# A change to a kernel

A Trainium2 kernel in Tile. Each change is traced through the code before it is run; then its result is given, and at the end why.

## The inputs

From the reference program:

~~~python
D_MODEL = 1024
BATCH = 1
SEQ = 256
DEPTH = 1
CONV_DIM = 512
CONV_GROUPS = 8
CONV_K = 3
HGRN_HEADS = 4
HGRN_DK = 128
HGRN_DV = 128
HGRN_FDIM = HGRN_HEADS * HGRN_DK
HGRN_VDIM = HGRN_HEADS * HGRN_DV
CHUNK = 32
N_BRANCH = 2
IN_COL_SIZES = (CONV_DIM, CONV_DIM, CONV_DIM,
                HGRN_FDIM, HGRN_FDIM, HGRN_FDIM, HGRN_VDIM, HGRN_VDIM,
                D_MODEL, D_MODEL)
IN_COLS = 3 * CONV_DIM + 3 * HGRN_FDIM + 2 * HGRN_VDIM + N_BRANCH * D_MODEL
N_EXPERTS = 32
TOP_K = 4
D_FF = D_MODEL
SWIGLU_ALPHA = 1.702
SWIGLU_LIMIT = 7.0
MOE_BLOCK = 256
DN_ALPHA = (2.0 * DEPTH) ** 0.25
DN_BETA = (8.0 * DEPTH) ** -0.25
LN_EPS = 1e-5
RMS_EPS = 1e-6
kernel_name = "hybrid_conv_hgrn2_moe_deepnorm_encoder"
_drawn_inputs = setup_inputs
def setup_inputs(seed: int = 0) -> dict:
    key = jax.random.key(seed)
    ks = jax.random.split(key, 20)
    f32 = jnp.float32
    def nrm(k, shape, s):
        return jax.random.normal(k, shape, f32) * s
    return {
        "x": nrm(ks[0], (BATCH, SEQ, D_MODEL), 1.0),
        "w_in": nrm(ks[1], (DEPTH, D_MODEL, IN_COLS), D_MODEL ** -0.5),
        "conv_w": nrm(ks[2], (DEPTH, CONV_K, CONV_DIM), CONV_K ** -0.5),
        "p_a": nrm(ks[3], (DEPTH, CONV_DIM, D_MODEL), CONV_DIM ** -0.5),
        "hgrn_lb_logits": nrm(ks[4], (2, DEPTH + 1, HGRN_FDIM), 0.3),
        "hgrn_norm_w": 1.0 + nrm(ks[5], (DEPTH, HGRN_VDIM), 0.02),
        "p_b": nrm(ks[6], (DEPTH, HGRN_VDIM, D_MODEL), HGRN_VDIM ** -0.5),
        "w_o": nrm(ks[7], (DEPTH, D_MODEL, D_MODEL), D_MODEL ** -0.5 * DN_BETA),
        "ln1_g": 1.0 + nrm(ks[8], (DEPTH, D_MODEL), 0.02),
        "ln1_b": nrm(ks[9], (DEPTH, D_MODEL), 0.02),
        "w_router": nrm(ks[10], (DEPTH, D_MODEL, N_EXPERTS), D_MODEL ** -0.5),
        "b_router": nrm(ks[11], (DEPTH, N_EXPERTS), 0.01),
        "w1": nrm(ks[12], (DEPTH, N_EXPERTS, D_MODEL, 2 * D_FF), D_MODEL ** -0.5),
        "b1": nrm(ks[13], (DEPTH, N_EXPERTS, 2 * D_FF), 0.01),
        "w2": nrm(ks[14], (DEPTH, N_EXPERTS, D_FF, D_MODEL), D_FF ** -0.5 * DN_BETA),
        "b2": nrm(ks[15], (DEPTH, N_EXPERTS, D_MODEL), 0.01),
        "ln2_g": 1.0 + nrm(ks[16], (DEPTH, D_MODEL), 0.02),
        "ln2_b": nrm(ks[17], (DEPTH, D_MODEL), 0.02),
    }
def setup_inputs(seed=0):
    import zlib
    import numpy as np
    out = dict(_drawn_inputs(seed))
    spreads = {}
    factors = {'hgrn_lb_logits': 5.659,
     'hgrn_norm_w': 8.0,
     'b_router': 3.28,
     'b1': 8.0,
     'b2': 8.0,
     'ln2_g': 2.857,
     'ln2_b': 2.874}
    for name, (base, spread) in spreads.items():
        noise = np.random.default_rng([zlib.crc32(name.encode()), seed]).standard_normal(out[name].shape)
        drawn = base * np.exp(spread * noise) if base else spread * noise
        out[name] = __import__('jax').numpy.asarray(drawn.astype(out[name].dtype))
    for name, factor in factors.items():
        out[name] = (out[name] * factor).astype(out[name].dtype)
    return out
~~~

## The kernel

This version passes the check below. Parts that the changes do not touch are left out, as marked.

~~~python
from contextlib import ExitStack
import concourse.bass as bass
import concourse.tile as tile
from concourse import mybir
from concourse._compat import with_exitstack
from concourse.bass import ds
from concourse.masks import make_identity
F32 = mybir.dt.float32
BF16 = mybir.dt.bfloat16
I32 = mybir.dt.int32
U32 = mybir.dt.uint32
F32R = mybir.dt.float32r
AF = mybir.ActivationFunctionType
OP = mybir.AluOpType
AX = mybir.AxisListType
P = 128
T = 256
NT = T // P
DM = 1024
NK = DM // P
NH = 4
CH = 32
NCH = T // CH
NE = 32
TOPK = 4
DFF = 1024
CAP = 64
OFF = 1024.0
NA, NB, NC_, ND = 4, 9, 4, 4
DN_ALPHA = 2.0 ** 0.25
LIMIT = 7.0
SW_ALPHA = 1.702
LN_EPS = 1e-5
RMS_EPS = 1e-6
@with_exitstack
def encoder(ctx: ExitStack, tc: tile.TileContext, x, w_in, conv_w, p_a, lbl, norm_w, p_b, w_o, ln1_g, ln1_b,
# ... lines 37 to 42 left out
    mm = nc.tensor.matmul
    H2 = 2 * P
    const = ctx.enter_context(tc.tile_pool(name="const", bufs=1))
    psum = ctx.enter_context(tc.tile_pool(name="psum", bufs=4, space=bass.MemoryType.PSUM))
    chunks_a = ctx.enter_context(tc.tile_pool(name="chunks_a", bufs=NA, side="right"))
    mix_ctx = ExitStack()
    m1 = mix_ctx.enter_context(tc.tile_pool(name="operands", bufs=1))
    sp = mix_ctx.enter_context(tc.tile_pool(name="split", bufs=3))
    m2_ctx = ExitStack()
    mp = m2_ctx.enter_context(tc.tile_pool(name="mixer", bufs=1))
    rt = ctx.enter_context(tc.tile_pool(name="routing", bufs=1, side="right"))
    chunks_b = ctx.enter_context(tc.tile_pool(name="chunks_b", bufs=NB, side="right"))
    chunks_c = ctx.enter_context(tc.tile_pool(name="chunks_c", bufs=NC_, side="right"))
    def bank(tag, name):
        return psum.tile([P, 512], F32, name=name, tag=tag)
    def rows_chunk(src, k, pool=chunks_a, cuts=1):
        ck = pool.tile([P, 2048], F32, name="ck")
        if k == 1:
            nc.sync.dma_start(ck, src)
            return ck
        v, src = ck.rearrange("p (k f) -> p k f", k=k), src.rearrange("(k p) f -> p k f", p=P)
        for i in range(cuts):
            ks = slice(i * k // cuts, (i + 1) * k // cuts)
            nc.sync.dma_start(v[:, ks], src[:, ks])
        return v
    xs = const.tile([P, NT, DM], F32, name="xs")
    nc.sync.dma_start(xs[:, 0, :], x[0:P, :])
    nc.sync.dma_start(xs[:, 1, :], x[P:T, :])
    xh = m1.tile([P, NK, T], F32R, name="xh", tag="xh")
    xl = m1.tile([P, NK, T], F32R, name="xl", tag="xl")
    yah = m1.tile([P, 4, T], F32R, name="yah", tag="yah")
    yal = m1.tile([P, 4, T], F32R, name="yal", tag="yal")
    ybh = m1.tile([P, 4, T], F32R, name="ybh", tag="ybh")
    ybl = m1.tile([P, 4, T], F32R, name="ybl", tag="ybl")
    NR = 64
    rows = mp.tile([NR, P], F32, name="rows")
    def load_rows():
        nc.sync.dma_start(rows[0:16, :], lbl.rearrange("a l (h d) -> (a l h) d", d=P))
        nc.sync.dma_start(rows[16:28, :], conv_w.rearrange("k (j d) -> (k j) d", d=P))
        nc.sync.dma_start(rows[28:32, :], norm_w.rearrange("a (h d) -> (a h) d", d=P))
        nc.sync.dma_start(rows[32:40, :], ln1_g.rearrange("a (k d) -> (a k) d", d=P))
        nc.sync.dma_start(rows[40:48, :], ln1_b.rearrange("a (k d) -> (a k) d", d=P))
        nc.sync.dma_start(rows[48:56, :], ln2_g.rearrange("a (k d) -> (a k) d", d=P))
        nc.sync.dma_start(rows[56:64, :], ln2_b.rearrange("a (k d) -> (a k) d", d=P))
    ident = const.tile([P, P], F32, name="ident")
    make_identity(nc, ident)
    mhalf = const.tile([P, 2], F32, name="mhalf")
    nc.vector.memset(mhalf, -0.5)
    seg = mp.tile([P, 2 * T], F32, name="seg")
    nc.vector.memset(seg, 1.0)
    nc.vector.memset(seg.rearrange("p (c t) -> p c t", t=CH)[:, :, 0:1], 0.0)
    smask_f = mp.tile([P, 2, NT, CH], F32, name="smask_f")
    nc.vector.memset(smask_f, 1.0)
    for c4 in range(4):
# ... lines 97 to 101 left out
    smask = mp.tile([P, 2, NT, CH], U32, name="smask")
    nc.vector.tensor_copy(smask, smask_f)
    tri = const.tile([P, P], BF16, name="tri")
# ... lines 105 to 109 left out
    ones_sq = const.tile([P, P], BF16, name="ones_sq")
    nc.vector.memset(ones_sq, 1.0)
    iota_e = const.tile([P, NE], F32, name="iota_e")
    nc.gpsimd.iota(iota_e, pattern=[[1, NE]], base=0, channel_multiplier=0, allow_small_or_imprecise_dtypes=True)
    iota_s = const.tile([P, CAP], F32, name="iota_s")
    nc.gpsimd.iota(iota_s, pattern=[[1, CAP]], base=-int(OFF), channel_multiplier=0,
                   allow_small_or_imprecise_dtypes=True)
    ones_row = const.tile([1, P], F32, name="ones_row")
    nc.vector.memset(ones_row, 1.0)
    stack = const.tile([P, NE], F32, name="stack")
# ... lines 120 to 122 left out
    sel = const.tile([96, NE], BF16, name="sel")
    nc.vector.tensor_copy(sel, stack[0:96, :])
    cols = const.tile([P, NR], F32, name="cols")
    lg4 = cols[:, 0:16].rearrange("p (a l h) -> p a l h", a=2, l=2)
    taps = cols[:, 16:28].rearrange("p (k j) -> p k j", k=3)
    nw = cols[:, 28:32]
    g1c, b1c, g2c, b2c = cols[:, 32:40], cols[:, 40:48], cols[:, 48:56], cols[:, 56:64]
    lb = mp.tile([P, 2, NH], F32, name="lb")
    oml = mp.tile([P, 2, NH], F32, name="oml")
    def constants():
        cp = bank("b", "cp")
        nc.tensor.transpose(cp[:, 0:NR], rows, ident[0:NR, 0:NR])
        yield
        nc.vector.tensor_copy(cols, cp[:, 0:NR])
        lmax = mp.tile([P, 2, NH], F32, name="lmax")
        nc.vector.tensor_max(lmax, lg4[:, :, 0], lg4[:, :, 1])
        lex = mp.tile([P, 2, 2, NH], F32, name="lex")
        for l in range(2):
            nc.vector.tensor_sub(lex[:, :, l], lg4[:, :, l], lmax)
        nc.scalar.activation(lex, lex, AF.Exp)
        yield
        lsum = mp.tile([P, 2, NH], F32, name="lsum")
        nc.vector.tensor_add(lsum, lex[:, :, 0], lex[:, :, 1])
        nc.vector.reciprocal(lsum, lsum)
        nc.vector.tensor_mul(lb, lex[:, :, 0], lsum)
        nc.vector.tensor_scalar(oml, lb, -1.0, 1.0, op0=OP.mult, op1=OP.add)
        yield
    def mm3(dst, pairs, start, stop):
        todo = [(st[a], mv[b]) for a, b in ((0, 0), (0, 1), (1, 0)) for st, mv in pairs]
        for i, (st, mv) in enumerate(todo):
            mm(dst, st, mv, start=start and i == 0, stop=stop and i == len(todo) - 1, skip_group_check=True)
    def two_parts(hi, lo, src, eng):
        nc.scalar.copy(hi, src)
        eng.tensor_tensor(lo, src, hi, op=OP.subtract)
    assert (NB, NC_) == (9, 4)
    hold_c = [chunks_c.tile([P, 2048], F32, name="ck") for _ in range(NC_)]
    cc = hold_c[0][:, 0:512].rearrange("p (i t) -> p i t", i=2)
    z = hold_c[0][:, 512:1028].rearrange("p (i t) -> p i t", i=2)
    dgs = hold_c[0][:, 1028:1540].rearrange("p (i n e) -> p i n e", i=2, n=NT)
    qT, gwT = (hold_c[1][:, i * 1024:(i + 1) * 1024].rearrange("p (h t) -> p h t", h=NH) for i in range(2))
    sg = [hold_c[2 + q // 2][:, q % 2 * 1024:(q % 2 + 1) * 1024].rearrange("p (i n t) -> p i n t", i=2, n=2)
          for q in range(4)]
    hold = [chunks_b.tile([P, 2048], F32, name="ck") for _ in range(NB)]
    half_of = lambda n, i: hold[n][:, i * 1024:(i + 1) * 1024]
    dirs = lambda n, i: half_of(n, i).rearrange("p (d h t) -> p d h t", d=2, h=2)
    xx0, sig1, omf, qt, kt, kd, sig0, lf = [dirs(*n) for n in ((0, 0), (0, 1), (1, 0), (3, 0), (3, 1), (4, 0), (8, 0),
                                                              (8, 1))]
    sig, xxs = [sig0, sig1], [xx0, sig0]
    dec = half_of(1, 1).rearrange("p (d t) -> p d t", d=2)
    kns = half_of(4, 1).rearrange("p (i d n e) -> p i d n e", i=2, d=2, n=NT)
    vm = hold[5].rearrange("p (n h c e) -> p n h c e", n=NT, h=2, c=4)
    Ss = [hold[6 + i].rearrange("p (d c e) -> p d c e", d=2, c=NCH) for i in range(2)]
    vs = rt.tile([P, 2, NT, 2, P], F32, name="v", tag="xg")
    cfs = rt.tile([P, 2, 2, NT, CH], F32, name="cf", tag="oneh", bufs=2)
    ybs = [rt.tile([P, NT, P], F32, name="yb", tag=t, bufs=n) for t, n in (("oneh", 2), ("oh", 1))]
    nc.gpsimd.memset(vm, 0.0)
    nc.gpsimd.memset(dgs, 0.0)
    mxh = mxl = None
    op_, held = [], []
    steps, loads, loaded = [], [], []
    later, tasks, parts, last_use = [], [], {}, {}
    def add_load(load):
        loads.append(load)
        return len(loads) - 1
    def add_step(ck, view, shape, products, after=None, tiles=None):
        last_use[ck] = len(steps)
        steps.append((ck, view, shape, products, after, tiles))
    def load_on(n):
        while len(loaded) < len(loads) and (len(loaded) < NA or last_use[len(loaded) - NA] < n):
            loaded.append(loads[len(loaded)]())
    def split(n):
        ck, view, shape, _, _, tiles = steps[n]
        src = view(loaded[ck])
        if tiles:
            hi, lo = tiles()
        else:
            hi = sp.tile([P] + shape, F32R, name="hi")
            lo = sp.tile([P] + shape, F32R, name="lo")
        nc.scalar.copy(hi, src)
        (nc.gpsimd if n % 4 == 3 and n < 56 else nc.vector).tensor_tensor(lo, src, hi, op=OP.subtract)
        parts[n] = (hi, lo)
    ahead, PF = [], [26, 31, 32, 35, 36, 38, 39, 40, 42, 47, 47, 53, 58, 58]
    pools = {"a": chunks_a, "b": chunks_b, "c": chunks_c}
    ring = "b" * NB + "c" * NC_ + "a" * NA + "d" * ND
    turn = [0]
    def slot():
        turn[0] += 1
        return pools[ring[(turn[0] - 1) % len(ring)]]
    def load_w1_part(e, k):
        return rows_chunk(w1[e, k * P:(k + 1) * P, :], 1, slot())
    def load_w2_part(e, q):
        return rows_chunk(w2[e, 2 * q * P:(2 * q + 2) * P, :], 2, slot())
    def load_ahead():
        e, j = divmod(len(ahead), NK + 4)
        ahead.append(load_w1_part(e, j) if j < NK else load_w2_part(e, j - NK))
    def run(first, last):
        for n in range(first, last):
            if n + 2 < len(steps):
# ... lines 221 to 236 left out
    def project(c0, after, natural=False):
        state = {}
        def half(h):
            def products(w, i):
                if h == 0 and i == 0:
                    state["ps"] = bank("a", "pj").rearrange("p (i f) -> p i f", i=2)
                pv = state["ps"]
                s = slice(i * P, (i + 1) * P)
                if natural:
                    pairs = [((xh[:, k, s], xl[:, k, s]), (w[0][:, k - 4 * h, :], w[1][:, k - 4 * h, :]))
                             for k in range(4 * h, 4 * h + 4)]
                else:
                    pairs = [((w[0][:, k - 4 * h, s], w[1][:, k - 4 * h, s]), (xh[:, k, :], xl[:, k, :]))
                             for k in range(4 * h, 4 * h + 4)]
                mm3(pv[:, i, :], pairs, h == 0 and i == 0, h == 1)
            return products
        ck = add_load(lambda: rows_chunk(w_in[:, c0:c0 + H2], NK, cuts=2 if c0 == 1536 else 1))
# ... lines 254 to 256 left out
    def got_q(p):
        def f(ps):
            hs = slice(2 * p, 2 * p + 2)
            nc.scalar.activation(qT[:, hs, :], ps, AF.Sigmoid)
            later.append(lambda: nc.vector.tensor_mul(qT[:, hs, :], qT[:, hs, :], ps))
        return f
    def got_f(p, d):
        def f(ps):
            nc.scalar.activation(sig[p][:, d], ps, AF.Sigmoid)
        return f
    def got_i(p):
        def f(ps):
            nc.vector.tensor_copy(vs[:, p], ps.rearrange("p n (h e) -> p n h e", h=2))
        return f
    def factors(p):
        s = sig[p]
        for d in range(2):
            for h2 in range(2):
                h = 2 * p + h2
                nc.vector.tensor_scalar(s[:, d, h2], s[:, d, h2], oml[:, d, h:h + 1], lb[:, d, h:h + 1], op0=OP.mult,
                                        op1=OP.add)
        yield
        yield
        nc.scalar.activation(lf, s, AF.Ln)
        nc.gpsimd.tensor_scalar(omf, s, -1.0, 1.0, op0=OP.mult, op1=OP.add)
        yield
        yield
        lff = lf.rearrange("p d h t -> p d (h t)")
        nc.vector.tensor_tensor_scan(dec[:, 0, :], seg, lff[:, 0, :], 0.0, op0=OP.mult, op1=OP.add)
        nc.vector.tensor_tensor_scan(dec[:, 1, ::-1], seg, lff[:, 1, ::-1], 0.0, op0=OP.mult, op1=OP.add)
        yield
        yield
        p0, nchk = dec.ap[0], 2 * NCH
        b4 = dec.rearrange("p d (c t) -> p d c t", t=CH)
        bref = bass.AP(tensor=dec.tensor, offset=dec.offset + CH // 2 - 1, ap=[p0, [2 * T + 1, 2], [CH, nchk], [0, CH]])
        blast = bass.AP(tensor=dec.tensor, offset=dec.offset + CH - 1, ap=[p0, [2 * T - CH + 1, 2], [CH, nchk], [0, CH]])
        flat = lambda z: z.rearrange("p d h t -> p (d h t)")
        four = lambda z: z.rearrange("p d h (c t) -> p d (h c) t", t=CH)
        xx = xxs[p]
        nc.vector.tensor_tensor(four(xx), b4, bref, op=OP.subtract)
        nc.gpsimd.tensor_tensor(four(kd), blast, b4, op=OP.subtract)
        yield
        yield
        qb = qT[:, None, 2 * p:2 * p + 2, :].to_broadcast([P, 2, 2, T])
        nc.scalar.activation(flat(qt), flat(xx), AF.Exp)
        yield
        nc.scalar.activation(flat(kt), flat(xx), AF.Exp, scale=-1.0)
        nc.vector.tensor_mul(qt, qt, qb)
        yield
        nc.scalar.activation(flat(kd), flat(kd), AF.Exp)
        nc.vector.tensor_mul(kt, kt, omf)
        yield
        nc.scalar.activation(flat(lf), dec.rearrange("p d t -> p (d t)"), AF.Exp)
        nc.gpsimd.tensor_tensor(kd, kd, omf, op=OP.mult)
        yield
        nc.gpsimd.tensor_tensor(xx, lf, qb, op=OP.mult)
        for c4 in range(4):
            r = slice(c4 * CH, (c4 + 1) * CH)
            nc.vector.tensor_copy(vm[r, :, :, c4, :], vs[r, p])
        yield
    def head(h):
        p, h2 = h // 2, h % 2
        v, qp, eb, dg, kn, S, yb = vs[:, p], xxs[p], lf, dgs[:, h2], kns[:, h2], Ss[h2], ybs[h2]
        sc = bank("b", "sc")[:, 0:2 * NT * CH].rearrange("p (d n t) -> p d n t", d=2, n=NT)
        for d in range(2):
            for tt in range(NT):
# ... lines 323 to 332 left out
        yield
        nc.scalar.copy(kn, kv4)
        nc.vector.copy_predicated(cf, smask, sc)
        for c4 in range(4):
            r = slice(c4 * CH, (c4 + 1) * CH)
            nc.vector.tensor_add(dg[r, :, r], cf[r, 0], cf[r, 1])
        yield
        for i in range(2):
            kvp = []
            for d in range(2):
                tt = i if d == 0 else 1 - i
                kvp.append(bank("b", "kvp").rearrange("p (c e) -> p c e", c=4))
                mm(kvp[d], kn[:, d, tt, :], vm[:, tt, h2, :, :], start=True, stop=True)
            yield
            for n in range(4 * i, min(4 * i + 4, NCH - 1)):
                for d in range(2):
                    step = 1 if d == 0 else -1
                    c = (0 if d == 0 else NCH - 1) + step * n
                    if n == 0:
                        nc.vector.tensor_copy(S[:, d, c + step, :], kvp[d][:, c % 4, :])
                    else:
                        last = c * CH + (CH - 1 if d == 0 else 0)
                        nc.vector.scalar_tensor_tensor(S[:, d, c + step, :], S[:, d, c, :],
                                                       eb[:, d, h2, last:last + 1], kvp[d][:, c % 4, :], op0=OP.mult,
                                                       op1=OP.add)
            yield
        o = bank("b", "o")[:, 0:NT * P].rearrange("p (n e) -> p n e", n=NT)
        for tt in range(NT):
            mm(o[:, tt, :], dg[:, tt, :], v[:, tt, h2, :], start=True, stop=False, skip_group_check=True)
            todo = [(d, tt * 4 + c4) for d in range(2) for c4 in range(4)
                    if (d, tt * 4 + c4) not in ((0, 0), (1, NCH - 1))]
            for d, c in todo:
                c4 = c % 4
# ... lines 366 to 368 left out
        ss = mp.tile([P, NT], F32, name="ss", bufs=2)
        for tt in range(NT):
            nc.scalar.activation(yb[:, tt, :], o[:, tt, :], AF.Square, accum_out=ss[:, tt:tt + 1])
        yield
        nc.vector.tensor_scalar(ss, ss, 1.0 / P, RMS_EPS, op0=OP.mult, op1=OP.add)
        rs = mp.tile([P, NT], F32, name="rs", bufs=2)
        nc.gpsimd.tensor_tensor(rs, ss, mhalf[:, 0:NT], op=OP.pow)
        yield
        for tt in range(NT):
            nc.vector.tensor_scalar(yb[:, tt, :], o[:, tt, :], rs[:, tt:tt + 1], None, op0=OP.mult)
        yield
        tp = bank("b", "ytp")
        for tt in range(NT):
            nc.tensor.transpose(tp[:, tt * P:(tt + 1) * P], yb[:, tt, :], ident)
        yield
        yt = yb.rearrange("p n e -> p (n e)")
        nc.vector.tensor_mul(yt, tp[:, 0:T], gwT[:, h, :])
        yield
        two_parts(ybh[:, h, :], ybl[:, h, :], yt, nc.gpsimd)
    def got_c(p):
        def f(ps):
            nc.scalar.copy(cc, ps)
            nc.gpsimd.memset(z[:, :, 0:1], 0.0)
            nc.gpsimd.memset(z[:, :, T + 1:T + 2], 0.0)
        return f
    def got_h(p):
        def f(ps):
            nc.vector.tensor_mul(z[:, :, 1:T + 1], cc, ps)
            def conv():
                for i in range(2):
                    j = 2 * p + i
                    nc.vector.tensor_scalar(cc[:, i], z[:, i, 0:T], taps[:, 0, j:j + 1], None, op0=OP.mult)
                    for n in (1, 2):
                        nc.vector.scalar_tensor_tensor(cc[:, i], z[:, i, n:n + T], taps[:, n, j:j + 1], cc[:, i],
                                                       op0=OP.mult, op1=OP.add)
            later.append(conv)
        return f
    def got_b(p):
        def f(ps):
            nc.vector.tensor_mul(cc, cc, ps)
            later.append(lambda: two_parts(yah[:, 2 * p:2 * p + 2, :], yal[:, 2 * p:2 * p + 2, :], cc, nc.gpsimd))
        return f
    def got_g(p):
        def f(ps):
            hs = slice(2 * p, 2 * p + 2)
            nc.scalar.activation(gwT[:, hs, :], ps, AF.Sigmoid)
            def silu():
                for i in range(2):
                    h = 2 * p + i
                    nc.vector.scalar_tensor_tensor(gwT[:, h, :], gwT[:, h, :], nw[:, h:h + 1], ps[:, i, :],
                                                   op0=OP.mult, op1=OP.mult)
            later.append(silu)
        return f
    def got_gate(q, i):
        return lambda ps: nc.scalar.activation(sg[q][:, i], ps, AF.Sigmoid)
    wr = const.tile([P, NK, NE], F32, name="wr")
    br_col = mp.tile([NE, 1], F32, name="br_col")
    bsp = const.tile([96, 2 * DM], BF16, name="bsp")
    rrow = const.tile([P, 2, NE], F32, name="rrow")
    def load_small():
        nc.sync.dma_start(wr, w_r.rearrange("(k p) e -> p k e", p=P))
        nc.sync.dma_start(br_col, b_r.rearrange("a e -> e a"))
        yield
    def biases():
        def load(src):
            bf = half_of(2, len(bfs) % 2)[0:96]
            for r in range(3):
                nc.sync.dma_start(bf[r * NE:(r + 1) * NE, :], src)
            return bf
        bfs = []
        for i in range(2):
            bfs.append(load(b1[:, i * DM:(i + 1) * DM]))
        yield
        for i in range(2):
            bf, dst = bfs[i], bsp[:, i * DM:(i + 1) * DM]
            nc.scalar.copy(dst, bf)
            yield
            for n in (2 * NE, NE):
                nc.gpsimd.tensor_tensor(bf[0:n], bf[0:n], dst[0:n], op=OP.subtract)
                yield
                nc.scalar.copy(dst[0:n], bf[0:n])
            yield
    def router_constants():
        gb = cols[:, 32:48].rearrange("p (i k) -> p k i", i=2)
        pe_ = bank("b", "pe_")
        for k in range(NK):
            g = slice(k % 4 * NE, (k % 4 + 1) * NE)
            mm(pe_[g, 0:2], wr[:, k, :], gb[:, k, :], start=k < 4, stop=k >= 4)
        yield
        nc.vector.tensor_tensor(wr, wr, g1c[:, :, None].to_broadcast([P, NK, NE]), op=OP.mult)
        rcol = mp.tile([P, 2], F32, name="rcol")
        nc.vector.tensor_copy(rcol, pe_[:, 0:2])
        nc.vector.tensor_add(rcol[0:NE, 1:2], rcol[0:NE, 1:2], br_col)
        yield
        pr_ = bank("b", "pr_")
        for i in range(2):
            mm(pr_[:, i * NE:(i + 1) * NE], rcol[:, 1 - i:2 - i].to_broadcast([P, P]), stack, start=True, stop=True)
        yield
        nc.vector.tensor_copy(rrow, pr_[:, 0:2 * NE].rearrange("p (i e) -> p i e", i=2))
        yield
    def branch(q, i):
# ... lines 470 to 473 left out
        def products(wp, jj):
            if jj == 0:
                state["ps"] = bank("a", "ab").rearrange("p (i t) -> p i t", i=2)
            s = slice(jj * P, (jj + 1) * P)
            mm3(state["ps"][:, jj, :], [((wp[0][:, k, s], wp[1][:, k, s]), (yh[:, k, :], yl[:, k, :]))
                                        for k in range(4)], jj == 0, True)
        def after():
            nc.vector.tensor_mul(sg[q][:, i], sg[q][:, i], state["ps"])
            if i:
                nc.vector.tensor_tensor(sg[q][:, 0], sg[q][:, 0], sg[q][:, 1], op=OP.add)
                two_parts(mxh[:, 2 * q:2 * q + 2, :], mxl[:, 2 * q:2 * q + 2, :], sg[q][:, 0], nc.vector)
        add_step(branch_ck[i], lambda ck: ck[:, :, (q % 2) * H2:(q % 2 + 1) * H2], [4, H2], products, after)
    branch_ck = {}
    def out_step(k):
        if k % 2 == 0:
            branch_ck["o"] = add_load(lambda: rows_chunk(w_o[k * P:(k + 2) * P, :], 2))
        def products(w, tt):
            if k >= 4:
                if tt:
                    held.append((k, w))
                return
            if k == 0 and tt == 0:
                op_.extend([bank("b", f"op{n}{i}") for i in range(2)] for n in range(NT))
            for i in range(2):
                c, s = slice(i * 512, (i + 1) * 512), slice(tt * P, (tt + 1) * P)
                mm3(op_[tt][i], [((mxh[:, k, s], mxl[:, k, s]), (w[0][:, c], w[1][:, c]))], k == 0, False)
        tiles = None
        if k >= 6:
            tags = ("yah", "yal") if k == 6 else ("ybh", "ybl")
            tiles = lambda: [m1.tile([P, 1024], F32R, name=f"wo{k}{i}", tag=t) for i, t in enumerate(tags)]
        add_step(branch_ck["o"], lambda ck: ck[:, k % 2, :], [1024], products, None, tiles)
# ... lines 505 to 526 left out
    for k in range(NK):
        out_step(k)
    tasks += [[0.5, constants(), 1], [3, load_small(), 2], [7, factors(0), 1], [13.5, head(0), 1],
              [14.5, head(1), 1], [20.5, factors(1), 1], [28, head(2), 1], [29, head(3), 1], [8, biases(), 4],
              [44, router_constants(), 2]]
    ENG = {mybir.EngineType.SP, mybir.EngineType.PE, mybir.EngineType.Activation, mybir.EngineType.DVE,
           mybir.EngineType.Pool}
    with tc.manual_schedule(engines=ENG):
        loaded.append(loads[0]())
        load_rows()
        load_on(0)
        tps = [bank("ab"[kk % 2], "tp").rearrange("p (k t) -> p k t", k=2) for kk in range(NK // 2)]
        for tt in range(NT):
            for k in range(NK):
                nc.tensor.transpose(tps[k // 2][:, k % 2, tt * P:(tt + 1) * P], xs[:, tt, k * P:(k + 1) * P], ident)
        for kk in range(NK // 2):
            two_parts(xh[:, 2 * kk:2 * kk + 2, :], xl[:, 2 * kk:2 * kk + 2, :], tps[kk], nc.vector)
            if kk == 1:
                split(0)
        split(1)
        run(0, n_in)
        mxh = m1.tile([P, NK, T], F32R, name="mxh", tag="xh")
        mxl = m1.tile([P, NK, T], F32R, name="mxl", tag="xl")
# ... lines 550 to 553 left out
    def wo_part(tt, i, part):
        c, s = slice(i * 512, (i + 1) * 512), slice(tt * P, (tt + 1) * P)
        for k, w in part:
            mm3(op_[tt][i], [((mxh[:, k, s], mxl[:, k, s]), (w[0][:, c], w[1][:, c]))], False, k == NK - 1)
    def moe_tile(n):
        shape, dt, bufs = {"g": ([P, 512], F32, 1), "s": ([P, 512], F32, 1), "a": ([P, 512], F32, 1),
                           "aT": ([P, 4, P], F32, 1), "gT": ([P, 2, NT, P], F32, 1),
                           "ys0": ([P, 512], F32, 1), "ys1": ([P, 512], F32, 1),
                           "gated": ([P, NT, 3, CAP], F32, 1), "xg": ([P, NK, 2 * CAP], F32, 1),
                           "oneh": ([P, NT, 2, CAP], F32, 2)}[n]
        return (rt if n in ("xg", "oneh") else ep).tile(shape, dt, name=n, tag=n, bufs=bufs)
    def swiglu(gl, ln):
        g, s, a = moe_tile("g"), moe_tile("s"), moe_tile("a")
        nc.vector.tensor_scalar(g, gl, LIMIT, None, op0=OP.min)
        nc.scalar.activation(s, g, AF.Sigmoid, scale=SW_ALPHA)
        nc.vector.tensor_tensor(g, g, s, op=OP.mult)
        nc.vector.tensor_scalar(a, ln, LIMIT, -LIMIT, op0=OP.min, op1=OP.max)
        nc.vector.scalar_tensor_tensor(a, a, 1.0, g, op0=OP.add, op1=OP.mult)
        return a
    def bias_mm(dst, e, lo, n=512, start=True, **kw):
        mm(dst, sel[:, e:e + 1].to_broadcast([96, CAP]), bsp[:, lo:lo + n], start=start, stop=False, **kw)
    def first_layer(e, xg, c1, aT=None):
        e2 = e % 2
        hb = [bank("a", f"hb{i}") for i in range(2)]
# ... lines 578 to 597 left out
    def norm_factors(stats, tag):
        nf = rt.tile([P, 4], F32, name=f"nf{tag}")
        mu, var, ve, rs = (nf[:, i:i + 1] for i in range(4))
        nc.vector.bn_aggr(nf[:, 0:2], stats)
        nc.vector.tensor_scalar(ve, var, LN_EPS, None, op0=OP.add)
        nc.gpsimd.tensor_tensor(rs, ve, mhalf[:, 0:1], op=OP.pow)
        return mu, rs
    zn = xs
    msk = rt.tile([P, NT, NE], BF16, name="msk")
    mx = rt.tile([P, NT, 8], F32, name="mx")
    oh = rt.tile([P, NT * TOPK, NE], F32, name="oh", tag="oh")
    pos = const.tile([P, NT, NE], F32, name="pos")
    oneh0 = moe_tile("oneh")
    g0 = [None, None]
    def gather0(tt, ks=range(NK)):
        for k in ks:
            if tt == 0 and k % 4 == 0:
                g0[k // 4] = bank("b", f"g0{k}")
            mm(g0[k // 4][:, k % 4 * P:(k % 4 + 1) * P], zn[:, tt, k * P:(k + 1) * P],
               oneh0[:, tt].rearrange("p e s -> p (e s)"), start=tt == 0 and k % 4 == 0, stop=tt == 1,
               skip_group_check=True)
    def route(tt):
        hT = rt.tile([P, NK, P], F32, name="hT", tag="xg")
        st = rt.tile([P, 2, 6], F32, name=f"st1{tt}")
        for i in range(2):
# ... lines 623 to 625 left out
            if i:
                mu, rs = norm_factors(st, f"1{tt}")
                nm = rt.tile([P, 2], F32, name=f"nm{tt}")
# ... lines 629 to 642 left out
        r4 = rt.tile([P, P], F32, name="r4")
# ... lines 644 to 647 left out
        mm(lp, r4, stack, start=True, stop=True)
        lg = rt.tile([P, NE], F32, name="lg")
# ... lines 650 to 654 left out
        ix = rt.tile([P, 8], U32, name="ix")
        nc.vector.max(mx[:, tt, :], lg)
        nc.vector.max_index(ix, mx[:, tt, :], lg)
        ixf = rt.tile([P, TOPK], F32, name="ixf")
# ... lines 659 to 673 left out
    with tc.manual_schedule(engines={mybir.EngineType.PE, mybir.EngineType.DVE}):
# ... lines 675 to 703 left out
        gather0(1)
    def gathered(gp, xg, kk):
        for k4 in range(4):
            k = 4 * kk + k4
            src = gp[:, k4 * P:(k4 + 1) * P]
            if kk:
                nc.scalar.activation(xg[:, k, :], src, AF.Identity, bias=b1c[:, k:k + 1], scale=g1c[:, k:k + 1])
            else:
                nc.vector.tensor_scalar(xg[:, k, :], src, g1c[:, k:k + 1], b1c[:, k:k + 1], op0=OP.mult, op1=OP.add)
    mix_ctx.close()
    ep = ctx.enter_context(tc.tile_pool(name="experts", bufs=1, reuse_waits="tile"))
    pools["d"] = ctx.enter_context(tc.tile_pool(name="chunks_d", bufs=ND, side="right", reuse_waits="tile"))
    acc = ep.tile([P, NT, DM], F32, name="acc")
    for kk in range(2):
        gathered(g0[kk], xg0, kk)
    nxt = (oneh0, xg0)
    gt = const.tile([P, NT, NE], F32, name="gt")
    gov = const.tile([P, NT, NE], F32, name="gov")
    over_i = const.tile([1, 1], I32, name="over_i")
    def gates():
        e4 = rt.tile([P, NT, TOPK], F32, name="e4")
        nc.vector.tensor_tensor(e4, mx[:, :, 0:TOPK], mx[:, :, 0:1].to_broadcast([P, NT, TOPK]), op=OP.subtract)
        nc.scalar.activation(e4, e4, AF.Exp)
        s4 = rt.tile([P, NT], F32, name="s4")
# ... lines 728 to 735 left out
        for tt in range(NT):
            mm(cnt[0:1, 0:NE], ones_sq[:, 0:1], msk[:, tt, :], start=tt == 0, stop=tt == NT - 1)
        over = rt.tile([1, 2], F32, name="over")
# ... lines 739 to 741 left out
    def load_w1(e):
        return [load_w1_part(e, k) if i >= n_ahead else ahead[i] for k, i in ((k, e * 12 + k) for k in range(NK))]
    def load_w2(e):
        return [load_w2_part(e, q) if i >= n_ahead else ahead[i] for q, i in ((q, e * 12 + NK + q) for q in range(4))]
    n_ahead = len(ahead)
    def row_b(cols_, half):
        ps = bank("b", "row_b")
        for k4 in range(4):
            k = half * 4 + k4
            mm(ps[:, k4 * P:(k4 + 1) * P], cols_[:, k:k + 1].to_broadcast([P, P]), ident, start=True, stop=True)
        return ps
    def places(g):
        es = slice(2 * g, 2 * g + 2)
        oneh = moe_tile("oneh")
        nc.vector.tensor_tensor(oneh, iota_s[:, None, None, :].to_broadcast([P, NT, 2, CAP]),
                                pos[:, :, es, None].to_broadcast([P, NT, 2, CAP]), op=OP.is_equal)
        return oneh
    def gather(oneh):
        xg = moe_tile("xg")
        for kk in range(2):
            gp = bank("a", "gthp")
            for k4 in range(4):
                k = 4 * kk + k4
                for tt in range(NT):
                    mm(gp[:, k4 * P:(k4 + 1) * P], zn[:, tt, k * P:(k + 1) * P],
                       oneh[:, tt].rearrange("p e s -> p (e s)"), start=tt == 0, stop=tt == NT - 1)
            gathered(gp, xg, kk)
        return xg
    def weighted(g, oneh):
        es = slice(2 * g, 2 * g + 2)
        gated = moe_tile("gated")
        nc.vector.tensor_tensor(gated[:, :, 0:2], oneh, gt[:, :, es, None].to_broadcast([P, NT, 2, CAP]), op=OP.mult)
        nc.vector.tensor_copy(gated[:, :, 2], gated[:, :, 0])
        return gated
    def scatter_weights(gated):
        tp = bank("b", "gtp").rearrange("p (o n t) -> p o n t", o=2, n=NT)
        for tt in range(NT):
            for o in range(2):
                nc.tensor.transpose(tp[:, o, tt, :], gated[:, tt, o:o + 2].rearrange("p e s -> p (e s)"), ident)
        gT = moe_tile("gT")
        nc.scalar.copy(gT, tp)
        return gT
    def second_layer(e, y, aT, c2, kts=range(NK)):
        for kt in kts:
            hh, j = kt // 4, kt % 4
            for half in range(2):
                ct = half ^ (e % 2)
                mm(y[half][ct * 64:(ct + 1) * 64, :], aT[:, j, hh * 64:(hh + 1) * 64],
                   c2[kt // 2][:, kt % 2, half * 512:(half + 1) * 512], start=kt == 0, stop=kt == NK - 1)
    def outputs(y):
        ys = [moe_tile("ys0"), moe_tile("ys1")]
        for half in range(2):
            nc.scalar.copy(ys[half], y[half])
        return ys
    def combine(g, ys, gT, part):
        for tt, half in [(tt, half) for tt in range(NT) for half in range(2)][part]:
            cb = bank("b", "cb")
            mm(cb, gT[:, half, tt, :], ys[half], start=True, stop=True)
            s = slice(half * 512, (half + 1) * 512)
            if g == 0:
                nc.vector.tensor_copy(acc[:, tt, s], cb)
            else:
                nc.vector.tensor_add(acc[:, tt, s], acc[:, tt, s], cb)
    b2r = ep.tile([NE, DM], F32, name="b2r")
    nc.scalar.dma_start(b2r, b2)
    gmT = ep.tile([NE, T], F32, name="gmT")
    def gates_across():
        gm = rt.tile([P, NT, NE], F32, name="gm", tag="r4")
        nc.vector.tensor_sub(gm, gt, gov)
        tp = bank("b", "gmtp")
        for tt in range(NT):
            nc.tensor.transpose(tp[0:NE, tt * P:(tt + 1) * P], gm[:, tt, :], ident)
        nc.vector.tensor_copy(gmT, tp[0:NE, 0:T])
    def residual(i):
        s = slice(i * 512, (i + 1) * 512)
        g_b, b_b = row_b(g1c, i), row_b(b1c, i)
        for tt in range(NT):
            t = moe_tile("sa"[tt])
            nc.vector.tensor_tensor(t, zn[:, tt, s], g_b, op=OP.mult)
            nc.vector.tensor_tensor(t, t, b_b, op=OP.add)
            nc.vector.scalar_tensor_tensor(acc[:, tt, s], t, DN_ALPHA, acc[:, tt, s], op0=OP.mult, op1=OP.add)
        for tt in range(NT):
            bb = bank("b", "bb")
            mm(bb, gmT[:, tt * P:(tt + 1) * P], b2r[:, s], start=True, stop=True)
            nc.vector.tensor_add(acc[:, tt, s], acc[:, tt, s], bb)
    LAST = NE // 2 - 1
    before = None
# ... lines 829 to 860 left out
    CW = (128,) * 4
    c2b = []
    src = w2[eb_].rearrange("(k p) (h f) -> p k h f", p=P, h=2)
    lo = 0
    for cw in CW:
        nk = 2048 // (2 * cw)
        views = []
        for k0 in range(0, NK, nk):
            assert ring[turn[0] % len(ring)] != "a"
            ck = slot().tile([P, 2048], F32, name="ck").rearrange("p (k h f) -> p k h f", k=nk, h=2)
# ... lines 871 to 877 left out
    gb2, ys = (slot().tile([P, 2048], F32, name="ck").rearrange("p (i f) -> p i f", i=2) for _ in range(2))
# ... lines 879 to 883 left out
        for _ in range(3):
# ... lines 885 to 901 left out
    with tc.If(more > 0):
        with tc.For_i(0, NE, 1) as e:
            gcol = ep.tile([P, NT, 1], F32, name="gcol")
            nc.vector.tensor_copy(gcol, gov[:, :, ds(e, 1)])
            def bias(src, lo, dst):
                r = ep.tile([1, 512], F32, name="br", tag="g")
                nc.sync.dma_start(r, src[ds(e, 1), lo:lo + 512])
                mm(dst, ones_row, r, start=True, stop=False)
            for tt in range(NT):
                hT2 = rt.tile([P, NK, P], F32, name="hT2", tag="xg")
                for kk in range(2):
                    tp = bank("a", "rhtp")
                    for k4 in range(4):
                        k = kk * 4 + k4
                        nc.tensor.transpose(tp[:, k4 * P:(k4 + 1) * P], zn[:, tt, k * P:(k + 1) * P], ident)
                    gathered(tp, hT2, kk)
                hb = [bank("a", f"rb{i}") for i in range(4)]
                for i in range(4):
                    bias(b1, i * 512, hb[i])
                for k in range(NK):
                    ck = rows_chunk(w1[ds(e, 1), k * P:(k + 1) * P, :].rearrange("a p f -> (a p) f"), 1)
                    for i in range(4):
                        mm(hb[i], hT2[:, k, :], ck[:, i * 512:(i + 1) * 512], start=False, stop=k == NK - 1)
                aT2 = rt.tile([P, NK, P], F32, name="aT2", tag="xg")
# ... lines 926 to 944 left out
    st2 = [ep.tile([P, 8, 6], F32, name=f"st2{tt}") for tt in range(NT)]
    def last_layer(c, kts):
        cs = pieces[c]
        for half in range(2):
            h = slice((1 - half) * 64, (2 - half) * 64)
            if kts[0] == 0:
                yb[c].append(bank("b", "yb")[:, 0:CW[c]])
        for kt in kts:
            for half in range(2):
                h = slice((1 - half) * 64, (2 - half) * 64)
                mm(yb[c][half][h, :], aTb[:, kt % 4, kt // 4 * 64:(kt // 4 + 1) * 64], c2b[c][kt][:, half, :],
                   start=kt == 0, stop=kt == NK - 1)
    def last_rows(c):
        nc.scalar.copy(ys[64:P, 0, pieces[c]], yb[c][0][64:P, :])
        nc.vector.tensor_copy(ys[0:64, 1, pieces[c]], yb[c][1][0:64, :])
    def last_combine(c):
        cs, final = pieces[c], c == len(CW) - 1
        for tt in range(NT):
# ... lines 963 to 978 left out
    def last_sum():
        for tt in range(NT):
            cb = bank("a", "cbc").rearrange("p (h f) -> p h f", h=2)[:, :, 0:CW[-1]]
            for half in range(2):
                mm(cb[:, half, :], ident, halves[tt][:, half, pieces[-1]], start=half == 0, stop=False,
                   skip_group_check=True)
            cbs.append(cb)
    yb, cbs = [[] for _ in CW], []
    halves = [acc[:, tt, :].rearrange("p (h f) -> p h f", h=2) for tt in range(NT)]
    def first_pass(tt, s):
        nc.vector.scalar_tensor_tensor(o[tt][:, s], o[tt][:, s], nf[:, 0, tt:tt + 1], gb2[:, 0, s], op0=OP.subtract,
                                       op1=OP.mult)
    def second_pass(tt, s):
        nc.vector.scalar_tensor_tensor(o[tt][:, s], o[tt][:, s], nf[:, 3, tt:tt + 1], gb2[:, 1, s], op0=OP.mult,
                                       op1=OP.add)
        nc.sync.dma_start(out[tt * P:(tt + 1) * P, s], o[tt][:, s])
    with tc.manual_schedule(engines=ENG):
# ... lines 996 to 1006 left out
        nf = ep.tile([P, 4, NT], F32, name="nf2")
        for tt in range(NT):
# ... lines 1009 to 1011 left out
        SP_ = 576
# ... lines 1013 to 1016 left out
        nc.scalar.activation(n, n, AF.Identity, bias=nf[:, 2, 1:2], scale=nf[:, 3, 1:2])
# ... lines 1018 to 1024 left out
_INS = ["x", "w_in", "conv_w", "p_a", "hgrn_lb_logits", "hgrn_norm_w", "p_b", "w_o", "ln1_g", "ln1_b",
        "w_router", "b_router", "w1", "b1", "w2", "b2", "ln2_g", "ln2_b"]
_OUTS = [((1, 256, 1024), "float32")]
def kernel(**inputs):
# ... lines 1029 to 1035 left out
    for name in _INS:
        a = _np.ascontiguousarray(inputs[name])
        arrays[f"in_{name}_dram"] = a
        args.append(nc.dram_tensor(f"in_{name}_dram", a.shape, _mybir.dt.from_np(a.dtype), kind="ExternalInput").ap())
    for i, (shape, dtype) in enumerate(_OUTS):
        dt = _mybir.dt.from_np(_np.dtype(dtype))
        args.append(nc.dram_tensor(f"out_{i}_dram", shape, dt, kind="ExternalOutput").ap())
# ... lines 1043 to 1048 left out
~~~

## The check

Each version is built for the chip and then run in the instruction-level simulator with its race detector on. The run must end, and the outputs must be finite and agree with the reference within bounds. A version can fail by a data race, a semaphore race, a deadlock, NaN or inf, wrong values, a read of memory that it has not written, or a refusal by the build. The simulator fills memory that was never written with NaN and refuses most reads of bytes that still belong to an earlier tile. Tile gives a tile its slot at its first write; tiles of one tag take their slots in the order in which the code first writes them, while other ready work may be reordered; a deadlock over slots is found when the kernel is built. The race detector takes semaphore waits and drains, with what follows from them, as order. Queue order serves between TensorE's matmuls and transposes, except in the row-tile case below; on another engine it does not order a compute instruction's write after an earlier compute instruction's read, whatever the distance. It also counts as data races, when nothing orders them, two engines on one PSUM bank and 32-partition quadrant, reads included; two matmuls from different row tiles of one tiling mode into one bank and quadrant; and two Pool instructions in which different Q7 cores both read or both write the same 16 partitions, the cores being counted from each operand's start partition. A wait on an engine's compute instruction covers its earlier compute instructions. Most reads of SBUF or PSUM bytes last written under another tensor's name are refused, padding included.

## Change 1, to the kernel above

~~~diff
--- before.py
+++ after.py
@@ -54,7 +54,7 @@
     chunks_b = ctx.enter_context(tc.tile_pool(name="chunks_b", bufs=NB, side="right"))
     chunks_c = ctx.enter_context(tc.tile_pool(name="chunks_c", bufs=NC_, side="right"))
     def bank(tag, name):
-        return psum.tile([P, 512], F32, name=name, tag=tag)
+        return psum.tile([P, 512], F32, name=name, tag=tag, bufs={"a": 3, "b": 5}[tag])
     def rows_chunk(src, k, pool=chunks_a, cuts=1):
         ck = pool.tile([P, 2048], F32, name="ck")
         if k == 1:
@@ -129,6 +129,7 @@
     g1c, b1c, g2c, b2c = cols[:, 32:40], cols[:, 40:48], cols[:, 48:56], cols[:, 56:64]
     lb = mp.tile([P, 2, NH], F32, name="lb")
     oml = mp.tile([P, 2, NH], F32, name="oml")
+    noml = mp.tile([P, 2, NH], F32, name="noml")
     def constants():
         cp = bank("b", "cp")
         nc.tensor.transpose(cp[:, 0:NR], rows, ident[0:NR, 0:NR])
@@ -146,14 +147,15 @@
         nc.vector.reciprocal(lsum, lsum)
         nc.vector.tensor_mul(lb, lex[:, :, 0], lsum)
         nc.vector.tensor_scalar(oml, lb, -1.0, 1.0, op0=OP.mult, op1=OP.add)
+        nc.vector.tensor_scalar(noml, oml, -1.0, None, op0=OP.mult)
         yield
     def mm3(dst, pairs, start, stop):
         todo = [(st[a], mv[b]) for a, b in ((0, 0), (0, 1), (1, 0)) for st, mv in pairs]
         for i, (st, mv) in enumerate(todo):
             mm(dst, st, mv, start=start and i == 0, stop=stop and i == len(todo) - 1, skip_group_check=True)
-    def two_parts(hi, lo, src, eng):
+    def two_parts(hi, lo, src):
         nc.scalar.copy(hi, src)
-        eng.tensor_tensor(lo, src, hi, op=OP.subtract)
+        nc.vector.tensor_tensor(lo, src, hi, op=OP.subtract)
     assert (NB, NC_) == (9, 4)
     hold_c = [chunks_c.tile([P, 2048], F32, name="ck") for _ in range(NC_)]
     cc = hold_c[0][:, 0:512].rearrange("p (i t) -> p i t", i=2)
@@ -170,12 +172,10 @@
     sig, xxs = [sig0, sig1], [xx0, sig0]
     dec = half_of(1, 1).rearrange("p (d t) -> p d t", d=2)
     kns = half_of(4, 1).rearrange("p (i d n e) -> p i d n e", i=2, d=2, n=NT)
-    vm = hold[5].rearrange("p (n h c e) -> p n h c e", n=NT, h=2, c=4)
     Ss = [hold[6 + i].rearrange("p (d c e) -> p d c e", d=2, c=NCH) for i in range(2)]
     vs = rt.tile([P, 2, NT, 2, P], F32, name="v", tag="xg")
     cfs = rt.tile([P, 2, 2, NT, CH], F32, name="cf", tag="oneh", bufs=2)
     ybs = [rt.tile([P, NT, P], F32, name="yb", tag=t, bufs=n) for t, n in (("oneh", 2), ("oh", 1))]
-    nc.gpsimd.memset(vm, 0.0)
     nc.gpsimd.memset(dgs, 0.0)
     mxh = mxl = None
     op_, held = [], []
@@ -199,7 +199,7 @@
             hi = sp.tile([P] + shape, F32R, name="hi")
             lo = sp.tile([P] + shape, F32R, name="lo")
         nc.scalar.copy(hi, src)
-        (nc.gpsimd if n % 4 == 3 and n < 56 else nc.vector).tensor_tensor(lo, src, hi, op=OP.subtract)
+        nc.vector.tensor_tensor(lo, src, hi, op=OP.subtract)
         parts[n] = (hi, lo)
     ahead, PF = [], [26, 31, 32, 35, 36, 38, 39, 40, 42, 47, 47, 53, 58, 58]
     pools = {"a": chunks_a, "b": chunks_b, "c": chunks_c}
@@ -266,24 +266,26 @@
         return f
     def got_i(p):
         def f(ps):
-            nc.vector.tensor_copy(vs[:, p], ps.rearrange("p n (h e) -> p n h e", h=2))
+            nc.scalar.copy(vs[:, p], ps.rearrange("p n (h e) -> p n h e", h=2))
         return f
     def factors(p):
         s = sig[p]
         for d in range(2):
             for h2 in range(2):
                 h = 2 * p + h2
-                nc.vector.tensor_scalar(s[:, d, h2], s[:, d, h2], oml[:, d, h:h + 1], lb[:, d, h:h + 1], op0=OP.mult,
-                                        op1=OP.add)
-        yield
-        yield
-        nc.scalar.activation(lf, s, AF.Ln)
-        nc.gpsimd.tensor_scalar(omf, s, -1.0, 1.0, op0=OP.mult, op1=OP.add)
+                nc.scalar.activation(lf[:, d, h2], s[:, d, h2], AF.Ln, bias=lb[:, d, h:h + 1],
+                                     scale=oml[:, d, h:h + 1])
         yield
         yield
         lff = lf.rearrange("p d h t -> p d (h t)")
         nc.vector.tensor_tensor_scan(dec[:, 0, :], seg, lff[:, 0, :], 0.0, op0=OP.mult, op1=OP.add)
+        yield
         nc.vector.tensor_tensor_scan(dec[:, 1, ::-1], seg, lff[:, 1, ::-1], 0.0, op0=OP.mult, op1=OP.add)
+        for d in range(2):
+            for h2 in range(2):
+                h = 2 * p + h2
+                nc.scalar.activation(omf[:, d, h2], s[:, d, h2], AF.Identity, bias=oml[:, d, h:h + 1],
+                                     scale=noml[:, d, h:h + 1])
         yield
         yield
         p0, nchk = dec.ap[0], 2 * NCH
@@ -294,8 +296,8 @@
         four = lambda z: z.rearrange("p d h (c t) -> p d (h c) t", t=CH)
         xx = xxs[p]
         nc.vector.tensor_tensor(four(xx), b4, bref, op=OP.subtract)
-        nc.gpsimd.tensor_tensor(four(kd), blast, b4, op=OP.subtract)
-        yield
+        yield
+        nc.vector.tensor_tensor(four(kd), blast, b4, op=OP.subtract)
         yield
         qb = qT[:, None, 2 * p:2 * p + 2, :].to_broadcast([P, 2, 2, T])
         nc.scalar.activation(flat(qt), flat(xx), AF.Exp)
@@ -307,12 +309,9 @@
         nc.vector.tensor_mul(kt, kt, omf)
         yield
         nc.scalar.activation(flat(lf), dec.rearrange("p d t -> p (d t)"), AF.Exp)
-        nc.gpsimd.tensor_tensor(kd, kd, omf, op=OP.mult)
-        yield
-        nc.gpsimd.tensor_tensor(xx, lf, qb, op=OP.mult)
-        for c4 in range(4):
-            r = slice(c4 * CH, (c4 + 1) * CH)
-            nc.vector.tensor_copy(vm[r, :, :, c4, :], vs[r, p])
+        nc.vector.tensor_mul(kd, kd, omf)
+        yield
+        nc.vector.tensor_mul(xx, lf, qb)
         yield
     def head(h):
         p, h2 = h // 2, h % 2
@@ -337,24 +336,26 @@
             r = slice(c4 * CH, (c4 + 1) * CH)
             nc.vector.tensor_add(dg[r, :, r], cf[r, 0], cf[r, 1])
         yield
+        kvp = [bank("b", "kvp").rearrange("p (n d e) -> p n d e", n=NT, d=2) for _ in range(4)]
+        for tt in range(NT):
+            for d in range(2):
+                for c4 in range(4):
+                    r = slice(c4 * CH, (c4 + 1) * CH)
+                    mm(kvp[c4][:, tt, d, :], kn[r, d, tt, :], v[r, tt, h2, :], start=True, stop=True,
+                       skip_group_check=True)
+        yield
         for i in range(2):
-            kvp = []
-            for d in range(2):
-                tt = i if d == 0 else 1 - i
-                kvp.append(bank("b", "kvp").rearrange("p (c e) -> p c e", c=4))
-                mm(kvp[d], kn[:, d, tt, :], vm[:, tt, h2, :, :], start=True, stop=True)
-            yield
             for n in range(4 * i, min(4 * i + 4, NCH - 1)):
                 for d in range(2):
                     step = 1 if d == 0 else -1
                     c = (0 if d == 0 else NCH - 1) + step * n
+                    kv = kvp[c % 4][:, c // 4, d, :]
                     if n == 0:
-                        nc.vector.tensor_copy(S[:, d, c + step, :], kvp[d][:, c % 4, :])
+                        nc.scalar.copy(S[:, d, c + step, :], kv)
                     else:
                         last = c * CH + (CH - 1 if d == 0 else 0)
                         nc.vector.scalar_tensor_tensor(S[:, d, c + step, :], S[:, d, c, :],
-                                                       eb[:, d, h2, last:last + 1], kvp[d][:, c % 4, :], op0=OP.mult,
-                                                       op1=OP.add)
+                                                       eb[:, d, h2, last:last + 1], kv, op0=OP.mult, op1=OP.add)
             yield
         o = bank("b", "o")[:, 0:NT * P].rearrange("p (n e) -> p n e", n=NT)
         for tt in range(NT):
@@ -375,7 +376,7 @@
         nc.gpsimd.tensor_tensor(rs, ss, mhalf[:, 0:NT], op=OP.pow)
         yield
         for tt in range(NT):
-            nc.vector.tensor_scalar(yb[:, tt, :], o[:, tt, :], rs[:, tt:tt + 1], None, op0=OP.mult)
+            nc.scalar.activation(yb[:, tt, :], o[:, tt, :], AF.Copy, scale=rs[:, tt:tt + 1])
         yield
         tp = bank("b", "ytp")
         for tt in range(NT):
@@ -384,7 +385,7 @@
         yt = yb.rearrange("p n e -> p (n e)")
         nc.vector.tensor_mul(yt, tp[:, 0:T], gwT[:, h, :])
         yield
-        two_parts(ybh[:, h, :], ybl[:, h, :], yt, nc.gpsimd)
+        two_parts(ybh[:, h, :], ybl[:, h, :], yt)
     def got_c(p):
         def f(ps):
             nc.scalar.copy(cc, ps)
@@ -397,7 +398,7 @@
             def conv():
                 for i in range(2):
                     j = 2 * p + i
-                    nc.vector.tensor_scalar(cc[:, i], z[:, i, 0:T], taps[:, 0, j:j + 1], None, op0=OP.mult)
+                    nc.scalar.activation(cc[:, i], z[:, i, 0:T], AF.Copy, scale=taps[:, 0, j:j + 1])
                     for n in (1, 2):
                         nc.vector.scalar_tensor_tensor(cc[:, i], z[:, i, n:n + T], taps[:, n, j:j + 1], cc[:, i],
                                                        op0=OP.mult, op1=OP.add)
@@ -406,7 +407,7 @@
     def got_b(p):
         def f(ps):
             nc.vector.tensor_mul(cc, cc, ps)
-            later.append(lambda: two_parts(yah[:, 2 * p:2 * p + 2, :], yal[:, 2 * p:2 * p + 2, :], cc, nc.gpsimd))
+            later.append(lambda: two_parts(yah[:, 2 * p:2 * p + 2, :], yal[:, 2 * p:2 * p + 2, :], cc))
         return f
     def got_g(p):
         def f(ps):
@@ -444,7 +445,7 @@
             nc.scalar.copy(dst, bf)
             yield
             for n in (2 * NE, NE):
-                nc.gpsimd.tensor_tensor(bf[0:n], bf[0:n], dst[0:n], op=OP.subtract)
+                nc.vector.tensor_tensor(bf[0:n], bf[0:n], dst[0:n], op=OP.subtract)
                 yield
                 nc.scalar.copy(dst[0:n], bf[0:n])
             yield
@@ -481,7 +482,7 @@
             nc.vector.tensor_mul(sg[q][:, i], sg[q][:, i], state["ps"])
             if i:
                 nc.vector.tensor_tensor(sg[q][:, 0], sg[q][:, 0], sg[q][:, 1], op=OP.add)
-                two_parts(mxh[:, 2 * q:2 * q + 2, :], mxl[:, 2 * q:2 * q + 2, :], sg[q][:, 0], nc.vector)
+                two_parts(mxh[:, 2 * q:2 * q + 2, :], mxl[:, 2 * q:2 * q + 2, :], sg[q][:, 0])
         add_step(branch_ck[i], lambda ck: ck[:, :, (q % 2) * H2:(q % 2 + 1) * H2], [4, H2], products, after)
     branch_ck = {}
     def out_step(k):
@@ -540,7 +541,7 @@
             for k in range(NK):
                 nc.tensor.transpose(tps[k // 2][:, k % 2, tt * P:(tt + 1) * P], xs[:, tt, k * P:(k + 1) * P], ident)
         for kk in range(NK // 2):
-            two_parts(xh[:, 2 * kk:2 * kk + 2, :], xl[:, 2 * kk:2 * kk + 2, :], tps[kk], nc.vector)
+            two_parts(xh[:, 2 * kk:2 * kk + 2, :], xl[:, 2 * kk:2 * kk + 2, :], tps[kk])
             if kk == 1:
                 split(0)
         split(1)
~~~

### Trace

1. The diff, hunk by hunk.
 - `bank`: the PSUM pool's default of 4 per tag becomes `{"a": 3, "b": 5}`, still 8 banks.
 - `noml`: new [P,2,4] mixer tile, written in `constants`.
 - `two_parts` and `split`: the subtraction is always on VectorE; Pool leaves.
 - `vm` (view of `hold[5]`), its memset and its four copies are removed.
 - `got_i`: `vs` is written by ScalarE from PSUM.
 - `factors`: `Ln` takes pointer bias `lb` and scale `oml`; `omf` comes from `Identity` with `oml`, `noml`; `kd` and `xx` move to VectorE; some yields move.
 - `head`: four `kvp` banks of tag "b", K=32 matmuls, `S` seeded by ScalarE, `yb` scaled by ScalarE.
 - `conv`, `got_b`, `biases`, and the two_parts call in `head`: engine moves; the other two_parts callers only lose the argument.

2. The affine rewrite. The old text computed `s = s*oml + lb`, then `Ln(s)`, then `1 - s`. The new one gives `Ln(oml*s + lb)` into `lf`, and `omf = oml - oml*s = 1 - lb - oml*s`, since `oml = 1 - lb`. These agree. `s` is no longer overwritten, and `Identity` reads it raw. The next overwrite of `sig0` is through `xxs[1]` in `factors(1)`, after the `omf` read of `factors(0)` in code order. The Trainium skill (ScalarE: Activation LUTs) gives scale and bias as immediates or `[128,1]` per-partition operands, so the forms are legal. `noml` is written in `constants` (task 1) from `oml`, before `factors(0)` at 7. Values hold.

3. The engine moves. ScalarE and VectorE may both read PSUM, so `nc.scalar.copy(vs[:, p], ps...)` and `nc.scalar.copy(S..., kv)` are legal. `AF.Copy` with `scale=rs[:, tt:tt+1]` reads an SBUF [P,1] that Pool wrote; Tile places that wait. `S[:, d, c+step]` seeded by ScalarE is read next by VectorE, also a tracked dependency. The `biases` subtraction has `bf[0:n]` and `dst[0:n]` both starting at partition 0, so the two SBUF inputs share a quadrant.

4. Removal of `vm`. The printed readers of `vm` were the old `kvp` matmul and the copies; both go. `hold[5]` remains a tile with no printed write. Nothing printed reads `hold[5]`, so no NaN arises on the printed lines.

5. The K=32 matmuls. `kn[r, ...]` and `v[r, ...]` start at 32*c4, and the output is all 128 partitions. First trip: c4=0 writes `kvp[0]`, row tile 0; c4=1 writes `kvp[1]`, row tile 32; last, c4=3 writes `kvp[3]`, row tile 96. Do different row tiles share a bank? No: the index of the bank is c4 itself, so each bank sees one row tile in these loops. Each bank takes 2*2*128 = 512 floats, exactly 2 KiB. `start=True` four times in one bank clears bits, but each group is one matmul at disjoint columns, so nothing accumulates after the clear. The recurrence reads `kvp[c % 4][:, c // 4, d, :]`; for c=5 that is bank 1, tt=1, which matches chunk 5. The values are right.

6. Tag "b" in the mixer. `head(0)` starts at 13.5 and `head(1)` at 14.5, both with stride 1. Each head holds `sc`, whatever the partly omitted lines allocate for `kv4`, then four `kvp` live through both `i` trips. With five slots, `head(1)`'s four `kvp` must reuse slots of `head(0)`'s, whose last readers lie in its i=1 segment. Under `manual_schedule` TensorE would wait there. Whether the VectorE queue has an earlier instruction that needs a later matmul depends on `run` and `head`, both partly left out, so this stays open: possible, not shown.

7. Tag "b" elsewhere. `op_` takes four banks and the fifth is free, one more than before. `gather0` and `row_b` use at most two each at a time in the printed lines. Five is no tighter than four there.

8. Tag "a" now has three slots. The printed users outside the overflow path, in code order: `tps` uses two of each tag; `project` and `branch` one at a time; `first_layer` two `hb`; `gather` one `gthp` per pass; `cbc` two. These counts fit three as printed, overlap aside.

9. The overflow path inside `tc.If(more > 0)` is also built. It reads `hb = [bank("a", f"rb{i}") for i in range(4)]`. How many are live at once? `for i in range(4): bias(b1, i * 512, hb[i])` writes each first with `start=True, stop=False`. Then, for k = 0..7, `mm(hb[i], hT2[:, k, :], ck[...], start=False, stop=k == NK - 1)` writes all four for every k. So `rb0`, `rb1`, `rb2` take the three slots at i = 0, 1, 2. At i = 3, `rb3` needs a slot, which needs `rb0`, `rb1` or `rb2` to be released.

10. Could reordering release `rb0` early? Its last printed matmul is at k=7, needing the eighth `ck`. Those chunks come from `rows_chunk(..., 1)`, whose default pool is `chunks_a` with `NA` = 4 slots. First trip: `ck` for k=0 is read by i = 0..3. The chunk of k=4 needs the slot of an earlier chunk of this loop, at the latest once k = 0..3 fill all four. That earlier chunk is released only after its i=3 matmul, `mm(hb[3], ...)`, which must follow `rb3`'s bias matmul. That bias waits for a slot of tag "a". Thus `rb3` waits for `rb0`'s k=7 matmul (or that of `rb1` or `rb2`), that waits for chunk 7, chunk 7 for chunk 3's release, chunk 3 for `rb3`. The cycle closes for every one of the three possible slots.

11. Does the runtime condition spare it? The body is built whatever `more` holds, and slots are given out at scheduling. The override `bufs={"a": 3, ...}[tag]` applies to this call too, since it goes through `bank`. With the former four slots the loop fitted exactly, after the `rhtp` banks were released.

12. Weighing. The arithmetic, row tiles and operands close. The mixer's "b" pressure in step 6 is a possible fault. The certain one is four accumulators of tag "a" live together on three slots, with only four weight chunks to run ahead; no schedule frees a slot. The forecast is a deadlock over slots, met while the kernel is built.

Verdict before the run: it deadlocks (chance of passing: 4 in 100).

### Result

The version deadlocked.

~~~text
DeadlockException: Deadlock detected!
Tile rb3_6687 (needed by I-6699, InstMatmult from kernel.py::910) is waiting for a slot of tag 'a' of pool 'psum' (bufs=3); all of that tag's slots are held by rb0_6684, rb1_6685, rb2_6686.
Tile ck_6724 (needed by I-6725, InstDMACopy from kernel.py::61) is waiting for a slot of tag 'ck' (without tag= or offset=, a tile's tag is its name) of pool 'chunks_a' (bufs=4); all of that tag's slots are held by ck_6700, ck_6706, ck_6712, ck_6718.
If the tiles on a line above must be live at the same time, raise bufs= for their tag or give some of them another tag.
  line 1044, in kernel: with _tile.TileContext(nc) as tc:
~~~

## Trying a fix

Steps 9 and 10 found it: `rb0`, `rb1`, `rb2` hold the three slots of tag 'a', `rb3` waits for one, and the next chunk waits on the four of `chunks_a`. The fourth accumulator needs a bank outside 'a'; tag 'b' gained exactly one.

~~~diff
--- before.py
+++ after.py
@@ -917,5 +917,5 @@
                         nc.tensor.transpose(tp[:, k4 * P:(k4 + 1) * P], zn[:, tt, k * P:(k + 1) * P], ident)
                     gathered(tp, hT2, kk)
-                hb = [bank("a", f"rb{i}") for i in range(4)]
+                hb = [bank("ab"[i // 3], f"rb{i}") for i in range(4)]
                 for i in range(4):
                     bias(b1, i * 512, hb[i])
~~~

`rb0` to `rb2` fit the three slots of 'a' and `rb3` takes one of the five of 'b', so all four accumulators can live through the chunk loop. Four slots of 'b' remain for the left-out rest of the body, as many as before the change, and PSUM stays at eight banks. The remaining risk is a later fault that the failed build hid: three slots of 'a' in left-out lines, or a race in the rewritten mixer. Chance of passing: 82 in 100.

The patched version passed the check.

The run confirms the slot repair: with `rb3` on "b" the build ends and the check passes, though the patched version was not run on a chip. The three "a" slots also suffice for the left-out users. Whether the simulated inputs take the `tc.If(more > 0)` branch is not shown, so for that branch the pass bears out the build but not necessarily the values. The patch cures the fault and keeps all of change 1; it gives up one slot of "b" while `rb3` is live.

## Why change 1 failed

Tiles of one tag that must be live at the same time may not exceed that tag's `bufs`; the message and the code give the rule. Before the change the pool's default of four slots held exactly the four accumulators of the overflow branch, which every `w1` chunk of that branch feeds. No order of the instructions could replace the lost slot, since the chunk tiles that would let the accumulators finish are bounded as well.

On a chip. The build stops while the instructions are being ordered, so no program exists and nothing reaches a chip.

The trace in hindsight. Steps 9 and 10 decided it and hold. Step 4 wrongly counts the copies among the readers of `vm`: they wrote it, and its only printed reader was the old `kvp` matmul; nothing in the outcome turns on this. Step 6 left open a deadlock over the five "b" slots in the mixer, because `run` and parts of `head` are left out. The patched version keeps `head(0)` at 13.5 and `head(1)` at 14.5 and passes, so that risk did not come true. Step 8's allowance, overlap aside, is settled too: the patched version keeps three "a" slots.

To carry over. When a change splits or lowers the slots of a pool tag, list every tile taken under that tag, conditional blocks included, and compare the largest group that must be live at once with the new `bufs`.
